# A change to a kernel

A Trainium2 kernel in raw Bass. Each change is traced through the code before it is run; then its result is given, and at the end why.

## The inputs

From the reference program:

~~~python
D_MODEL = 1024
BATCH = 1
SEQ = 256
DEPTH = 1
MLA_HEADS = 8
MLA_NOPE_DIM = 64
MLA_ROPE_DIM = 32
MLA_V_DIM = 64
MLA_Q_RANK = 256
MLA_KV_RANK = 128
MLA_WIDTH = MLA_HEADS * MLA_V_DIM
MOBA_HEADS = 8
MOBA_HEAD_DIM = 64
MOBA_WIDTH = MOBA_HEADS * MOBA_HEAD_DIM
MOBA_BLOCK = 256
MOBA_TOPK = 3
MOBA_Q_CHUNK = 16
ATTN_Q_BLOCK = 128
ROPE_THETA = 10000.0
EPS = 1e-6
N_BRANCHES = 2
IN_SIZES = (MLA_Q_RANK, MLA_KV_RANK, MLA_ROPE_DIM, MLA_WIDTH,
            MOBA_WIDTH, MOBA_WIDTH, MOBA_WIDTH, MOBA_WIDTH, N_BRANCHES * D_MODEL)
D_IN = MLA_Q_RANK + MLA_KV_RANK + MLA_ROPE_DIM + MLA_WIDTH + 4 * MOBA_WIDTH + N_BRANCHES * D_MODEL
DEPTH_2 = 2
N_MIXERS = 2
N_NSA_LAYERS = (DEPTH_2 + 1) // 2
N_DIFF_LAYERS = DEPTH_2 // 2
HEAD_DIM = 64
ROPE_DIM = HEAD_DIM // 4
ROPE_THETA_2 = 500000.0
NSA_HEADS = D_MODEL // HEAD_DIM
NSA_GROUPS = 4
NSA_HPG = NSA_HEADS // NSA_GROUPS
CMP_BLOCK = 32
CMP_STRIDE = 16
CMP_HIDDEN = 2 * HEAD_DIM
SEL_BLOCK = 64
SEL_TOPK = 16
def setup_inputs(seed=0):
    out = dict(first_inputs(seed))
    for name, value in second_inputs(seed + 1).items():
        if name != "x":
            out[name + "_2"] = value
    return out
def setup_inputs(seed=0):
    import zlib
    import numpy as np
    out = dict(_drawn_inputs(seed))
    spreads = {}
    factors = {'b_ada': 4.206,
     'g_post': 3.764,
     'g_q_lat': 8.0,
     'g_kv_lat': 4.502,
     'b_merge': 8.0,
     'ln_mix_g_2': 8.0,
     'ln_mlp_g_2': 2.907,
     'b_ada_2': 2.736,
     'nsa_b_gate_2': 8.0,
     'nsa_q_gain_2': 8.0,
     'nsa_k_gain_2': 8.0,
     'nsa_pe_k_2': 8.0,
     'nsa_pe_v_2': 3.619,
     'diff_q_gain_2': 8.0,
     'diff_k_gain_2': 8.0,
     'diff_lk1_2': 3.637,
     'diff_lq2_2': 8.0,
     'diff_lk2_2': 8.0,
     'diff_subln_g_2': 173.413}
    for name, (base, spread) in spreads.items():
        noise = np.random.default_rng([zlib.crc32(name.encode()), seed]).standard_normal(out[name].shape)
        drawn = base * np.exp(spread * noise) if base else spread * noise
        out[name] = __import__('jax').numpy.asarray(drawn.astype(out[name].dtype))
    for name, factor in factors.items():
        out[name] = (out[name] * factor).astype(out[name].dtype)
    return out
~~~

## The kernel

This version passes the check below. Parts that the changes do not touch are left out, as marked.

~~~python
from contextlib import ExitStack
import math
import numpy as np
import concourse.bass as bass
from concourse import mybir
from concourse.alu_op_type import AluOpType as ALU
ACT = mybir.ActivationFunctionType
AX = mybir.AxisListType
F32 = mybir.dt.float32
F32R = mybir.dt.float32r
I32 = mybir.dt.int32
P = 128
S = 256
M = S // P
D = 1024
# ... lines 16 to 22 left out
PARTS = 3
# ... lines 24 to 31 left out
        self.chunks = []
# ... lines 33 to 40 left out
        self.turned = {"act": 0, "dve": 0}
# ... lines 42 to 52 left out
    def pair(self, stage, weight, kt, c0, n, lhs="hT", lhs0=0, T=False, key=None):
        spec = dict(stage=stage, lhs=lhs, lhs0=lhs0, n=n, T=T, key=c0 if key is None else key, parts=[])
        for k0 in range(0, kt, 4):
# ... lines 56 to 63 left out
    def work(self, stage, n, by="both"):
# ... lines 65 to 76 left out
def make_plan():
# ... lines 78 to 85 left out
    for name, c0 in (("z_mla", 416), ("z_mb", 2464)):
# ... lines 87 to 94 left out
    for layer, (first, n_first, mix_out) in enumerate((("nsa_in", 2608, "nsa_out"), ("diff_in", 3072, "diff_out"))):
# ... lines 96 to 101 left out
        for n0 in (0, 512):
            p.pair("mlp_out%d" % layer, "mlp_out%d" % layer, 32, n0, 512, lhs="hidT")
    for stage, n, by in (
            ("cols", 1, "dve"), ("x0", 4, "act"), ("latT", 2, "dve"), ("mbqT", 2, "both"), ("mbkT", 2, "both"),
# ... lines 106 to 112 stand in the diff
    p.unit0, p.pt0, u, t = {}, {}, 0, 0
    for name, n, nt in (("mb", 8, 8), ("mla", 8, 8), ("sel", 16, 16), ("win", 16, 16), ("diff", 16, 8)):
# ... lines 115 to 126 left out
    for q, (c, k, nk, k_w) in enumerate(p.parts):
        stage = next(p.jobs[2 * i]["stage"] for i, last in enumerate(p.last_part) if q <= last)
        key = next(p.jobs[2 * i]["key"] for i, last in enumerate(p.last_part) if q <= last)
        roots = stage.startswith("mlp_in") or (stage, key) in (("diff_in", 1024), ("diff_in", 2048))
        who = "pool" if q % 2 and not roots else "dve"
        n_low[who] += 1
        p.low_by.append(who)
        p.low_count.append(n_low[who])
# ... lines 135 to 142 left out
    def first_part(stage, key=0):
# ... lines 144 to 156 left out
    after = {}
# ... lines 158 to 161 left out
        after.setdefault(late[0] if late else max(fit, default=0), []).append(h)
    at, moved = 0, {}
    for h in range(8, 60):
        at = max(at, next(c for c, hs in after.items() if h in hs))
        if 2 * ATT_PIECES[0] <= h < 2 * ATT_PIECES[-1] + 2 + ADA_RING:
# ... lines 167 to 173 stand in the diff
    return p
def build(nc, t_in, out):
    plan = make_plan()
    jobs, works = plan.jobs, plan.works
    with ExitStack() as ctx:
# ... lines 179 to 184 left out
        sem = Named()
        bank = [ctx.enter_context(nc.psum_tensor("bank%d" % i, [P, 512], F32)) for i in range(8)]
# ... lines 187 to 193 left out
        A_ACT, A_QK, A_B = 9312, 24 * S, 2 * D
# ... lines 195 to 197 left out
        qk = region[:, A_ACT:A_ACT + A_QK].rearrange("p (a s) -> p a s", s=S)
        scrB = region[:, A_ACT + A_QK:]
# ... lines 200 to 203 left out
        scrA = sb("scratch_a", [P, M, D])
# ... lines 205 to 227 left out
        ss = sb("sum_squares", [P, 160])
        rstd = ss
        half_neg = sb("minus_half", [P, 64])
        stat = sb("stat", [P, 128])
        q_gain, k_gain = tiny[:, 0:64], tiny[:, 64:256].rearrange("p (a d) -> p a d", d=64)
# ... lines 233 to 256 left out
        nsa = act[:, 0:5216].rearrange("p (m n) -> p m n", m=M)
        q_rot = act[:, 5216:7264].rearrange("p (m n) -> p m n", m=M)
        k_dup = act[:, 7264:9312].rearrange("p (m a g c d) -> p m a g c d", m=M, a=2, g=4, c=2)
        kv_dup = q_rot.rearrange("p m (a g c d) -> p m a g c d", a=2, g=4, c=2)
        qcT, qrT, kselT, kwinT = qk[:, 0:8, :], qk[:, 8:16, :], qk[:, 16:20, :], qk[:, 20:24, :]
# ... lines 262 to 269 left out
        w_c1 = [v.rearrange("p (t n) -> p t n", n=P) for v in
                (act[:, 7264:9312], qk[:, 8:16, :].rearrange("p a s -> p (a s)"))]
        blockV = scrB[:, 0:1024].rearrange("p (f h d) -> p f h d", f=2, h=8)
        pcT = scrB[:, 1024:1536].rearrange("p (m f q) -> p m f q", m=M, f=2)
        pc = scrB[:, 1536:2016].rearrange("p (m n) -> p m n", m=M)
# ... lines 275 to 280 stand in the diff
        operand = {"hT": hT, "latT": latT, "hidT": hidT}
        def slot(c):
            w, k0, kt, c0, n = plan.chunks[c]
# ... lines 284 to 290 left out
        for name, src, i in (("nsa_in", "nsa_w_in_2", 0), ("nsa_out", "nsa_w_out_2", 0), ("diff_in", "diff_w_in_2", 0),
                             ("diff_out", "diff_w_out_2", 0), ("ck1", "nsa_w_ck1_2", 0), ("cv1", "nsa_w_cv1_2", 0),
                             ("mlp_in0", "w_mlp_in_2", 0), ("mlp_in1", "w_mlp_in_2", 1),
                             ("mlp_out0", "w_mlp_out_2", 0), ("mlp_out1", "w_mlp_out_2", 1)):
            weights[name] = t_in[src][i].rearrange("(t p) n -> p t n", p=P)
        ada2 = [t_in["w_ada_2"][i].rearrange("(t p) n -> p t n", p=P) for i in range(2)]
        def ada_slot(h):
            if h < ADA_FIRST:
                return region[:, 1024 + SLOT * h:1024 + SLOT * (h + 1)].rearrange("p (k n) -> p k n", k=4)
            return ada_ring[:, h % 2]
        def ada_arrived(h):
            return ("ada_first%d" % h, 16) if h < ADA_FIRST else ("ada_in%d" % (h % 2), 16 * ((h - ADA_FIRST) // 2 + 1))
        def piece_source(n):
            w, layer, c0 = plan.pieces[n]
            return (weights["w_ada"] if w == "w_ada" else ada2[layer]), c0
# ... lines 306 to 326 left out
        def turned(eng, stage):
            for who in ("act", "dve"):
                eng.wait_ge(sem["turned_" + who], plan.turned_after[stage][who])
# ... lines 330 to 333 left out
        def pair_copied(eng, stage, key):
            name, value = plan.job_free[2 * plan.pair_at[(stage, key)] + 1]
            eng.wait_ge(sem[name], value)
        pair_of = [p for p, q in enumerate(plan.last_part) for _ in range(q - (plan.last_part[p - 1] if p else -1))]
        def stage_parts(stage, key=None, a=None, b=None):
            return [q for q, p in enumerate(pair_of) if jobs[2 * p]["stage"] == stage and
                    (key is None or jobs[2 * p]["key"] == key)][a:b]
        def beside_parts(name, step):
            parts = {"mb": stage_parts("z_mla") + stage_parts("z_mb"), "mla": stage_parts("merge")}.get(name, [])
# ... lines 343 to 345 left out
        NORM_X = ["x0", "x1", "x2", "x3", "x4"]
# ... lines 347 to 352 stand in the diff
                        t_in["g_q_lat"][0], t_in["g_kv_lat"][0], t_in["diff_subln_g_2"][0]):
# ... lines 354 to 359 stand in the diff
                r += 16
            for layer in range(2):
                for half_ in range(2):
                    q = 32 * layer + 16 * half_
                    sp.dma_start(vec_rows2[q:q + 16, :], t_in["b_ada_2"][layer, 3072 * half_:3072 * half_ + 2048]
                                .rearrange("(r n) -> r n", n=P)).then_inc(sem["rows_in"], 16)
            for kind, n in plan.loads:
                if kind == "w":
                    w, k0, kt, c0, cn = plan.chunks[n]
                    if n >= RING:
                        for name, value in plan.chunk_free[n - RING].items():
                            sp.wait_ge(sem[name], value)
                    sp.dma_start(slot(n), weights[w][:, k0:k0 + kt, c0:c0 + cn]).then_inc(
                        sem["chunk_in%d" % (n % RING)], 16)
                else:
# ... lines 375 to 385 stand in the diff
            sp.wait_ge(sem["stored"], 16 * M)
        @block.tensor
        def _(pe):
# ... lines 389 to 405 left out
            def run_part(q):
                c, _, nk, k_w = plan.parts[q]
# ... lines 408 to 437 left out
            def run_stage(*which, after=None):
                for k, q in enumerate(stage_parts(*which)):
                    if after is not None and pair_of[q] == pair_of[stage_parts(*which)[0]]:
                        name, value = after(k)
                        pe.wait_ge(sem[name], value)
                    run_part(q)
# ... lines 444 to 452 left out
            def turn(stage, src, n_tiles, ready=None, per=2, rows=P):
                for i in range(0, n_tiles, per):
                    w = works[stage] + i // per
                    b = work_bank(w)
                    for k in range(i, min(i + per, n_tiles)):
                        for m in range(M):
                            if ready is not None and m + (i > 0) * M < M and k == i:
                                pe.wait_ge(sem[ready], m + 1)
                            s = src(k, m)
                            o = (k - i) * S + m * P
                            mm = pe.transpose(b[0:s.shape[-1], o:o + P], s, ident[:, :])
                    mm.then_inc(sem["work_ready"], 1)
# ... lines 465 to 491 left out
            def attention(name, heads, q, kk, v, d=64, comps=1):
                u0 = plan.unit0[name]
                for i in range(heads + 2):
                    if i < heads:
                        for c in range(comps):
                            scores(name, comps * i + c, q(i, c), kk(i, c))
                    one, two = beside_parts(name, i)
                    for q_ in one:
                        run_part(q_)
                    if 1 <= i <= heads:
                        turn_probs(name, i - 1, u0 + comps * (i - 1))
                    for q_ in two:
                        run_part(q_)
                    n = ATT_PIECES[0] + (i + heads * (name == "win")) // DT
                    if name in ("sel", "win") and i < heads and i % DT == 1 and n > ATT_PIECES[0]:
                        reduce_piece(n - 1)
                    if i >= 2:
                        values(name, i - 2, v(i - 2), d)
# ... lines 510 to 541 left out
            for n, (a, name) in enumerate(((1, "w_o_moba"), (0, "w_o_mla"))):
# ... lines 543 to 550 left out
                run_stage(name, after=low_of("uT", 2 * n))
            pe.wait_ge(sem["y_ready"], 4)
            turn("yT", lambda k, m: y_rows[:, m, k * P:(k + 1) * P], DT)
            run_stage("w_out", after=low_of("yT"))
# ... lines 555 to 561 stand in the diff
                    w = works["cmpin"] + 2 * a + i
                    b = work_bank(w)
                    for g in range(2):
                        for m in range(M):
# ... lines 566 to 572 stand in the diff
                w1 = w_c1[a]
                w = works["hid"] + a
                b = work_bank(w)
                for t in range(16):
                    h, i0 = t // 8, t // 8
# ... lines 578 to 584 stand in the diff
            pe.matmul(b[0:60, 0:64], hid[:, 0, :], w_c2[:, 0, :], start=True, stop=True).then_inc(sem["work_ready"], 1)
            pe.wait_ge(sem["hid_ready"], 1)
            b = work_bank(works["kv_cmp"] + 1)
            for f in range(2):
# ... lines 589 to 604 stand in the diff
                for odd in range(2):
                    b = work_bank(works["cmpS"] + 2 * m + odd)
                    lo = 64 * odd
                    for h in range(8):
# ... lines 609 to 615 stand in the diff
                for f in range(2):
                    mm = pe.transpose(b[0:120, f * P:(f + 1) * P], pc[:, m, 120 * f:120 * (f + 1)], ident[:, :])
                mm.then_inc(sem["work_ready"], 1)
            for m in range(M):
                pe.wait_ge(sem["turned_act"], plan.work_free[works["cmpT"] + m][1])
                pe.wait_ge(sem["turned_dve"], plan.work_free[works["kv_cmp"] + 1][1])
                for f in range(2):
                    b = work_bank(works["cmpO"] + 2 * m + f)
                    pe.matmul(b[:, :], pcT[0:120, m, f, :], blockV[0:120, f].rearrange("p h d -> p (h d)"),
# ... lines 625 to 634 stand in the diff
            pe.wait_ge(sem["o_rows_done"], 1)
            turn("o1T", lambda k, m: scrA[:, m, k * P:(k + 1) * P], DT)
            reduce_piece(ATT_PIECES[-1])
            run_stage("nsa_out", after=low_of("o1T"))
# ... lines 639 to 671 left out
        SS = {"x0": 0, "lat": 2, "y": 6, "x1": 8, "nsa": 10, "kc": 58, "x2": 59, "x3": 61, "diff": 63,
              "sub": 127, "x4": 143, "y2": 145}
        @block.scalar
        def _(act_e):
            e = act_e
            e.wait_ge(sem["turned_dve"], 1)
            e.activation(stat[:, 0:16], cols[:, 0:16], ACT.Sigmoid).then_inc(sem["sig_c"], 1)
            def turn_out(stage, i, put):
                w = works[stage] + i
                if w % 2 == 0:
                    e.wait_ge(sem["work_ready"], w + 1)
                    put(i, bank[4 + w % 2]).then_inc(sem["turned_act"], 1)
            def plain(dst, rows=P):
                def put(i, b):
                    return e.activation(dst[0:rows, 2 * i:2 * i + 2, :].rearrange("p a s -> p (a s)"),
                                        b[0:rows, :], ACT.Copy)
                return put
# ... lines 689 to 702 left out
            def split_high(q):
# ... lines 704 to 707 left out
                if q >= PARTS:
                    e.wait_ge(sem["part_done"], q - PARTS + 1)
                src, n = part_words(q)
                e.activation(high[:, q % PARTS, 0:n], src, ACT.Copy).then_inc(sem["high_ready"], 1)
# ... lines 712 to 717 left out
            def follow_stage(*which):
                for q in stage_parts(*which):
                    follow(q)
# ... lines 721 to 742 left out
            def take_job(j):
# ... lines 744 to 767 left out
                elif stage == "w_out":
                    e.activation(scrA[:, m, c0:c0 + n], b[:, 0:n], ACT.Copy).then_inc(sem["y_copied"], 1)
# ... lines 770 to 804 left out
            def attention(name, heads, comps=1):
                for i in range(heads + 2):
                    if name == "diff" and i >= 5:
                        sub_squares(i - 5)
                    if i < heads:
                        for c in range(comps):
                            exps(name, comps * i + c)
                    one, two = beside_parts(name, i)
                    for q in one:
                        follow(q)
                    if name == "mla" and i == heads:
                        copied(e, "merge")
                        e.activation(scrB[:, :], act[:, 832:2880], ACT.Sigmoid).then_inc(sem["z_sig"], 1)
                    if 1 <= i <= heads:
                        t = plan.pt0[name] + i - 1
                        e.wait_ge(sem["pt_ready"], t + 1)
                        if t >= 2:
                            e.wait_ge(sem["o_ready"], t - 1)
                        e.activation(probsT[:, t % 2, :], bank[6][:, 0:384], ACT.Copy).then_inc(sem["pt_taken"], 1)
                    for q in two:
                        follow(q)
# ... lines 826 to 837 left out
            e.wait_ge(sem["angles"], 1)
# ... lines 839 to 867 left out
            follow_stage("nsa_in", 1024)
# ... lines 869 to 898 stand in the diff
                e.activation(pcT[0:120, m].rearrange("p f q -> p (f q)"), bank[4 + w % 2][0:120, 0:256], ACT.Copy)\
# ... lines 900 to 909 stand in the diff
            follow_stage("mlp_in0")
            follow_stage("mlp_out0")
            norm_stage(3, "x_done2")
            for a in range(2):
# ... lines 914 to 916 left out
                for m in range(M):
                    e.activation((scrA[:, m, :], scrB[:, m * D:(m + 1) * D])[a], dif[:, m, a * D:(a + 1) * D],
                                 ACT.Square).then_inc(sem["diff_sq"], 1)
# ... lines 920 to 937 left out
        def _(pool):
# ... lines 939 to 957 left out
            e.memset(stat[:, 127:128], 0.0).then_inc(sem["masks_ready"], 1)
            def split_low(q):
                if q < len(plan.parts) and plan.low_by[q] == "pool":
                    e.wait_ge(sem["high_ready"], q + 1)
                    src, n = part_words(q)
                    e.tensor_tensor(low[:, q % PARTS, 0:n], src, high[:, q % PARTS, 0:n].bitcast(F32), ALU.subtract)\
                        .then_inc(sem["low_ready_pool"], 1)
            def follow_pairs(stage, keys):
                for key in keys:
                    for q in stage_parts(stage, key):
                        split_low(q + PARTS)
            def follow_stage(*stages):
                for q in range(len(plan.parts)):
                    if jobs[2 * pair_of[q]]["stage"] in stages:
                        split_low(q + PARTS)
            def root(name, groups, count, p=P):
                if count is not None:
                    e.wait_ge(sem["ss_" + name], count)
                for c, n, elements in groups:
                    chain(e.tensor_scalar(rstd[0:p, c:c + n], ss[0:p, c:c + n], 1.0 / elements, EPS, ALU.mult, ALU.add))
                for g, (c, n, _) in enumerate(groups):
                    e.tensor_tensor(rstd[0:p, c:c + n], rstd[0:p, c:c + n], half_neg[0:p, 0:n], ALU.pow)\
                        .then_inc(sem["rs_" + name], 1)
# ... lines 981 to 984 left out
            for dst, src in ((q_gain, t_in["nsa_q_gain_2"][0]), (tiny[:, 64:256], t_in["nsa_k_gain_2"].rearrange("l a d -> (l a d)")),
# ... lines 986 to 990 left out
                e.dma_start(dst, src.partition_broadcast(P)).then_inc(sem["tiny_in"], 16)
# ... lines 992 to 1005 left out
            root("x1", [(SS["x1"], 2, D)], 2)
            turned(e, "yT")
            for a, name in enumerate(("ck1", "cv1")):
                e.dma_start(w_c1[a], weights[name]).then_inc(sem["w_c1_in%d" % a], 16)
# ... lines 1010 to 1017 stand in the diff
            def square_hidden(layer):
# ... lines 1019 to 1041 left out
        def _(dve):
# ... lines 1043 to 1073 left out
            def half_piece(h):
                for k in range(4):
                    ada_tile(h // 2, 4 * (h % 2) + k)
            def piece_end(n):
                e.wait_ge(sem["piece_summed"], n + 1)
                use = piece_use(n)
                if use[0] == "col":
                    _, norm, part, c0, b0 = use
                    e.tensor_tensor(mod[:, norm, part, c0:c0 + 4], bank[3][:, 0:4], cols[:, b0:b0 + 4], ALU.add)\
                        .then_inc(sem["mod_taken"], 1)
                else:
# ... lines 1085 to 1087 left out
                    e.tensor_tensor(dst, bank[3][:, :], dst, ALU.add).then_inc(sem["mod_taken"], 1)
# ... lines 1089 to 1092 left out
            def turn_out(stage, i, put):
                w = works[stage] + i
                if w % 2 == 1:
                    e.wait_ge(sem["work_ready"], w + 1)
                    put(i, bank[5]).then_inc(sem["turned_dve"], 1)
            def plain(dst, rows=P):
                def put(i, b):
                    return e.tensor_copy(dst[0:rows, 2 * i:2 * i + 2, :].rearrange("p a s -> p (a s)"), b[0:rows, :])
                return put
# ... lines 1102 to 1147 left out
            def split_low(q):
                if q >= len(plan.parts) or plan.low_by[q] != "dve":
                    return
                e.wait_ge(sem["high_ready"], q + 1)
                src, n = part_words(q)
                e.tensor_tensor(low[:, q % PARTS, 0:n], src, high[:, q % PARTS, 0:n].bitcast(F32), ALU.subtract)\
                    .then_inc(sem["low_ready_dve"], 1)
# ... lines 1155 to 1165 left out
            def follow_stage(*which):
                for q in stage_parts(*which):
                    follow(q)
            def rope(x1, x2, c, s, o1, o2, tmp):
                e.tensor_tensor(tmp[0], x1, c, ALU.mult)
                e.tensor_tensor(tmp[1], x2, s, ALU.mult)
                e.tensor_tensor(tmp[2], x2, c, ALU.mult)
                chain(e.tensor_tensor(tmp[3], x1, s, ALU.mult))
                e.tensor_tensor(o1, tmp[0], tmp[1], ALU.subtract)
                return e.tensor_tensor(o2, tmp[2], tmp[3], ALU.add)
            def angles(kind, a, b, heads):
                return cs[:, :, kind, a:b].unsqueeze(2).to_broadcast([P, M, heads, b - a])
            def take_job(j):
                job = jobs[j]
                if job["stage"] == "w_out":
                    m, c0 = job["half"], job["c0"]
                    e.wait_ge(sem["y_copied"], 2 * (c0 // 512) + m + 1)
                    e.tensor_tensor(y_gated[:, m, c0:c0 + 512], scrA[:, m, c0:c0 + 512], gate[:, 0, c0:c0 + 512],
                                    ALU.mult).then_inc(sem["y_gated"], 1)
                if job["by"] == "dve":
# ... lines 1186 to 1197 left out
                    elif stage == "w_o_mla":
# ... lines 1199 to 1202 left out
                        e.tensor_tensor(y, y, t, ALU.add).then_inc(sem["y_ready"], 1)
# ... lines 1204 to 1222 left out
            def outputs(name, i):
# ... lines 1224 to 1226 left out
                if name == "diff":
                    e.wait_ge(sem["o_ready"], t + 1)
                    o = bank[7][:, r:r + 256].rearrange("p (m d) -> p m d", m=M)
                    e.tensor_copy(scrA[:, :, i * P:(i + 1) * P], o).then_inc(sem["o_taken"], 1)
# ... lines 1231 to 1242 left out
                else:
                    tmp = o_tmp[:, t % 2, :, :]
                    e.tensor_tensor(tmp, o, w, ALU.mult).then_inc(sem["o_taken"], 1)
# ... lines 1246 to 1248 left out
            def mla_rope_q():
                copied(e, "uq")
                tmp = [mla_tmp[:, i, 0:256].rearrange("p (m h d) -> p m h d", m=M, h=8) for i in range(4)]
# ... lines 1252 to 1254 left out
            def mla_rope_k():
                tmp = [mla_tmp[:, i, 0:32].rearrange("p (m d) -> p m d", m=M) for i in range(4)]
                r1, r2, c_, s_ = lat[:, :, 384:400], lat[:, :, 400:416], cs[:, :, 0, 0:16], cs[:, :, 1, 0:16]
# ... lines 1258 to 1263 left out
                e.tensor_tensor(v[:, :, :, 80:96], wide[2], wide[3], ALU.add).then_inc(sem["mla_roped"], 1)
            def gated(name):
                a = ("z_mla", "z_mb").index(name)
                e.wait_ge(sem["z_sig"], 1)
                e.wait_ge(sem["o_taken"], plan.pt0["mla" if a else "sel"])
# ... lines 1269 to 1292 left out
            def attention(name, heads, comps=1):
                for i in range(heads + 2):
                    if name == "diff" and i == 9:
                        norm_heads(0)
                    if i < heads:
                        for c in range(comps):
                            maxima(name, comps * i + c)
                        if comps == 2:
                            mix(i)
# ... lines 1302 to 1307 stand in the diff
                        n, k = ATT_PIECES[0] + (i + heads * (name == "win")) // DT, i % DT
                        ada_tile(n, k)
                        if k == 2 and n > ATT_PIECES[0]:
                            piece_end(n - 1)
                    if i >= 2:
                        outputs(name, i - 2)
# ... lines 1314 to 1353 left out
            e.tensor_scalar(trig[:, :, :, :], trig[:, :, :, :], LIMIT, -LIMIT, ALU.min, ALU.max)\
                .then_inc(sem["angles"], 1)
            chain(e.tensor_tensor(lam_tmp[:, :, :], lqk[:, 0:4:2, :], lqk[:, 1:4:2, :], ALU.mult))
            e.tensor_reduce(lam[:, 0:2], lam_tmp[:, :, :], AX.X, ALU.add).then_inc(sem["lam_sums"], 1)
            chain(e.tensor_scalar(q_gain, q_gain, HEAD_SCALE, None, ALU.mult))
            chain(e.tensor_scalar(dq_gain, dq_gain, HEAD_SCALE, None, ALU.mult))
            def mb_rope(a, stage):
                copied(e, stage)
                v = qk_mb[:, a].rearrange("p m (h d) -> p m h d", d=64)
                tmp = [rope_tmp[:, i, :].rearrange("p (m h d) -> p m h d", m=M, h=8) for i in range(4)]
                rope(v[:, :, :, 0:32], v[:, :, :, 32:64], angles(0, 16, 48, 8), angles(1, 16, 48, 8),
                     v[:, :, :, 0:32], v[:, :, :, 32:64], tmp).then_inc(sem["mb_roped"], 1)
# ... lines 1366 to 1400 left out
            for m in range(M):
                c = SS["y"] + m
                e.scalar_tensor_tensor(out=x[:, m, :], in0=y_gated[:, m, :], scalar=rstd[:, c:c + 1],
                                       in1=x[:, m, :], op0=ALU.mult, op1=ALU.add).then_inc(sem["x_done0"], 1)
            norm_stage(1)
            def scale_heads(v, c, heads, gain):
                r = rstd[:, c:c + heads].unsqueeze(2).to_broadcast([P, heads, 64])
                chain(e.tensor_tensor(v, v, r, ALU.mult))
                return e.tensor_tensor(v, v, gain.unsqueeze(1).to_broadcast([P, heads, 64]), ALU.mult)
# ... lines 1410 to 1417 left out
            for m in range(M):
                for c in range(2):
                    ins = e.tensor_copy(kv_dup[:, m, :, :, c, :].rearrange("p a g d -> p (a g) d"),
                                        nsa[:, m, 1024:1536].rearrange("p (b d) -> p b d", d=64))
            ins.then_inc(sem["kv_doubled"], 1)
            follow_stage("nsa_in", 2560)
            pair_copied(e, "nsa_in", 2560)
# ... lines 1425 to 1431 stand in the diff
                e.wait_ge(sem["work_ready"], w + 1)
                for half_ in range(2):
                    lo = 64 * half_
                    src = bank[4 + w % 2][lo:lo + 64, :].rearrange("p (g i t c) -> p g i t c", g=2, i=16, c=2)[:, :, :, :, half_]
                    for h in range(2):
                        for g in range(2):
                            pe0 = (C_PEK, C_PEV)[a] + 8 * h
# ... lines 1439 to 1452 stand in the diff
            e.wait_ge(sem["turned_dve"], plan.work_free[w][1])
            chain(e.tensor_tensor(k_cmp2[0:60, 0, :], k_cmp[0:60, :], k_cmp[0:60, :], ALU.mult))
            c = SS["kc"]
            e.tensor_reduce(ss[0:60, c:c + 1], k_cmp2[0:60, 0, :], AX.X, ALU.add).then_inc(sem["ss_kc"], 1)
            w = works["kv_cmp"] + 1
            e.wait_ge(sem["work_ready"], w + 1)
            for f in range(2):
# ... lines 1460 to 1466 stand in the diff
                e.tensor_reduce(ss[:, c:c + 16], scrA[:, m, :].rearrange("p (h d) -> p h d", d=64), AX.X, ALU.add)\
                    .then_inc(sem["ss_nsa_q"], 1)
            follow_stage("nsa_in", 1536, 0, 2)
# ... lines 1470 to 1475 left out
            for m in range(M):
                ins = scale_heads(nsa[:, m, 0:D].rearrange("p (h d) -> p h d", d=64), SS["nsa"] + 16 * m, 16, q_gain)
                if m:
# ... lines 1479 to 1491 stand in the diff
                p3 = pc[:, m, :].rearrange("p (h c) -> p h c", c=15)
# ... lines 1493 to 1499 left out
                chain(e.tensor_reduce(stat[:, 16 * m:16 * m + 16], p3, AX.X, ALU.max, negate=True))
                e.tensor_tensor(p3, p3, wide_h(stat[:, 16 * m:16 * m + 16], 15), ALU.add).then_inc(sem["pc_shifted"], 1)
            chain(e.tensor_copy(q_rot[:, :, :], nsa[:, :, 0:D]))
            v = q_rot.rearrange("p m (h d) -> p m h d", d=64)
            tmp = [k_dup_tmp[:, i, :].rearrange("p (m h d) -> p m h d", m=M, h=16) for i in range(4)]
# ... lines 1505 to 1516 stand in the diff
                e.wait_ge(sem["pc_exp"], m + 1)
                chain(e.tensor_reduce(s_, p3, AX.X, ALU.add))
                e.tensor_tensor(p3, p3, cmp_keep[:, m, :].unsqueeze(1).to_broadcast([P, 16, 15]), ALU.mult)\
                    .then_inc(sem["pc_ready"], 1)
# ... lines 1521 to 1541 stand in the diff
                    e.wait_ge(sem["work_ready"], w + 1)
                    s_ = stat[:, 32 + 16 * m + 8 * f:40 + 16 * m + 8 * f].unsqueeze(2).to_broadcast([P, 8, 64])
                    e.tensor_tensor(o_rows[:, m, 512 * f:512 * f + 512].rearrange("p (h d) -> p h d", d=64),
                                    bank[4 + w % 2][:, :].rearrange("p (h d) -> p h d", d=64), s_, ALU.mult)\
# ... lines 1546 to 1556 stand in the diff
            norm_stage(2)
            follow_stage("mlp_in0")
            follow_stage("mlp_out0")
            norm_stage(3)
            tmp = [scrA[:, 1, 256 * i:256 * i + 256].rearrange("p (m h d) -> p m h d", m=M, h=16) for i in range(4)]
            def diff_squares(a):
                for m in range(M):
                    e.wait_ge(sem["diff_sq"], 2 * a + m + 1)
                    src = scrA[:, m, :] if a == 0 else scrB[:, m * D:(m + 1) * D]
# ... lines 1566 to 1572 left out
            def diff_rope(a):
                v = dif[:, :, a * D:(a + 1) * D].rearrange("p m (h d) -> p m h d", d=64)
                rope(v[:, :, :, 0:8], v[:, :, :, 8:16], angles(0, 48, 56, 16), angles(1, 48, 56, 16),
                     v[:, :, :, 0:8], v[:, :, :, 8:16], tmp).then_inc(sem["dqk_roped"], 1)
# ... lines 1577 to 1629 left out
~~~

## The check

Each version is built for the chip and then run in the instruction-level simulator with its race detector on. The run must end, and the outputs must be finite and agree with the reference within bounds. A version can fail by a data race, a semaphore race, a deadlock, NaN or inf, wrong values, a read of memory that it has not written, or a refusal by the build. The simulator fills memory that was never written with NaN and refuses most reads of bytes that still belong to an earlier tile.

## Change 1, to the kernel above

~~~diff
--- before.py
+++ after.py
@@ -106,7 +106,7 @@
             ("mb", 8, "units"), ("mlaT", 8, "both"), ("mla", 8, "units"), ("uT", 4, "dve"), ("yT", 4, "dve"),
             ("x1", 4, "act"), ("cmpin", 4, "dve"), ("hid", 2, "dve"), ("kv_cmp", 2, "dve"), ("kcT", 1, "dve"),
             ("qcT", 4, "both"), ("cmpS", 4, "dve"), ("cmpT", 2, "act"), ("cmpO", 4, "dve"), ("qrT", 4, "both"),
-            ("kT", 4, "both"), ("sel", 16, "units"), ("win", 16, "units"), ("o1T", 4, "dve"), ("x2", 4, "act"),
+            ("kT0", 2, "both"), ("sel", 16, "units"), ("kT1", 2, "both"), ("win", 16, "units"), ("o1T", 4, "dve"), ("x2", 4, "act"),
             ("x3", 4, "act"), ("dqT", 4, "both"), ("dkT", 4, "both"), ("diff", 16, "units"), ("o2T", 4, "dve"),
             ("x4", 4, "act")):
         p.work(stage, n, by)
@@ -167,7 +167,7 @@
             at = p.parts[first_part("nsa_out")][0] + RING - 1
         moved.setdefault(at, []).append(h)
     after = moved
-    p.loads = [("ada", h) for h in range(8)]
+    p.loads = [("ada", h) for h in range(2, 8)]
     for c in range(len(p.chunks)):
         p.loads.append(("w", c))
         p.loads += [("ada", h) for h in after.get(c, [])]
@@ -275,6 +275,7 @@
         o_rows = scrA
         k_dup_tmp = scrA[:, 0, :].rearrange("p (a n) -> p a n", a=4)
         o_tmp = scrB[:, 0:256].rearrange("p (a m d) -> p a m d", a=2, m=M)
+        k_squares = [act[:, 7776:8288], act[:, 8800:9312]]
         dif = act[:, 0:6144].rearrange("p (m n) -> p m n", m=M)
         dqT, dkT = qk[:, 0:8, :], qk[:, 8:16, :]
         whole = probs[:, :, :].rearrange("p a n -> p (a n)").rearrange("p (a n) -> p a n", n=512)
@@ -347,6 +348,11 @@
         block = ctx.enter_context(nc.Block())
         @block.sync
         def _(sp):
+            def half_piece(h):
+                src, c0 = piece_source(h // 2)
+                k = 4 * (h % 2)
+                sp.dma_start(ada_slot(h), src[:, k:k + 4, c0:c0 + 512]).then_inc(sem[ada_arrived(h)[0]], 16)
+            half_piece(0)
             r = 0
             for src in (t_in["c"][0], t_in["c_2"][0], t_in["g_pre"][0], t_in["b_ada"][0, 0:2048],
                         t_in["ln_mix_g_2"].rearrange("a n -> (a n)"), t_in["ln_mlp_g_2"].rearrange("a n -> (a n)"),
@@ -354,6 +360,7 @@
                 n = src.shape[0] // P
                 sp.dma_start(vec_rows[r:r + n, :], src.rearrange("(r n) -> r n", n=P)).then_inc(sem["rows_in"], 16)
                 r += n
+            half_piece(1)
             for name in ("nsa_pe_k_2", "nsa_pe_v_2"):
                 sp.dma_start(vec_rows[r:r + 16, :], t_in[name][0].rearrange("(r a) d -> r (a d)", a=2))\
                     .then_inc(sem["rows_in"], 16)
@@ -375,11 +382,9 @@
                     if n == 4:
                         sp.dma_start(x[:, :, :], t_in["x"][0].rearrange("(m p) n -> p m n", p=P))\
                             .then_inc(sem["x_in"], 16)
-                    src, c0 = piece_source(n // 2)
                     if n >= ADA_FIRST + ADA_RING:
                         sp.wait_ge(sem["ada_used"], n - ADA_RING + 1)
-                    k = 4 * (n % 2)
-                    sp.dma_start(ada_slot(n), src[:, k:k + 4, c0:c0 + 512]).then_inc(sem[ada_arrived(n)[0]], 16)
+                    half_piece(n)
             for m in range(M):
                 sp.wait_ge(sem["x_done4"], m + 1)
                 sp.dma_start(out[0, m * P:(m + 1) * P, :], x[:, m, :]).then_inc(sem["stored"], 16)
@@ -555,7 +560,7 @@
             norm_turn(1)
             run_stage("nsa_in", 1024, after=split_x(1))
             run_stage("nsa_in", 2560)
-            run_stage("nsa_in", 0, 0, 2)
+            run_stage("nsa_in", 0, 0, 3)
             for a in range(2):
                 pe.wait_ge(sem["kv_doubled"], 1)
                 for i in range(2):
@@ -566,7 +571,8 @@
                             mm = pe.transpose(b[:, g * S + m * P:g * S + (m + 1) * P],
                                               kv_dup[:, m, a, 2 * i + g].rearrange("p c d -> p (c d)"), ident[:, :])
                     mm.then_inc(sem["work_ready"], 1)
-            run_stage("nsa_in", 0, 2, 4)
+            run_stage("nsa_in", 0, 3, 4)
+            run_stage("nsa_in", 512, 0, 2)
             for a in range(2):
                 pe.wait_ge(sem["turned_dve"], plan.work_free[works["cmpin"] + 2 * a + 1][1])
                 pe.wait_ge(sem["w_c1_in%d" % a], 16)
@@ -578,7 +584,7 @@
                     mm = pe.matmul(b[:, 0:60], w1[:, t, :], z_blk[:, a, h, :, i0:i0 + 15, t % 8],
                                    start=t == 0, stop=t == 15)
                 mm.then_inc(sem["work_ready"], 1)
-            run_stage("nsa_in", 512, 0, 2)
+            run_stage("nsa_in", 512, 2, 3)
             pe.wait_ge(sem["turned_dve"], plan.work_free[works["hid"]][1])
             pe.wait_ge(sem["w_c2_in"], 32)
             b = work_bank(works["kv_cmp"])
@@ -589,16 +595,17 @@
                 mm = pe.matmul(b[0:120, f * 64:(f + 1) * 64], hid_rep[:, f].rearrange("p g r c -> p (g r c)"),
                                w_c2[:, 1, :], start=True, stop=True)
             mm.then_inc(sem["work_ready"], 1)
-            run_stage("nsa_in", 512, 2, 4)
-            run_stage("nsa_in", 1536, 0, 2)
+            run_stage("nsa_in", 512, 3, 4)
+            run_stage("nsa_in", 1536, 0, 3)
             pe.wait_ge(sem["k_cmp_ready"], 1)
             b = work_bank(works["kcT"])
             pe.transpose(b[:, 0:60], k_cmp2[0:60].rearrange("p a d -> p (a d)"), ident[0:60, 0:60])\
                 .then_inc(sem["work_ready"], 1)
-            run_stage("nsa_in", 1536, 2, 4)
+            run_stage("nsa_in", 1536, 3, 4)
+            run_stage("nsa_in", 2048, 0, 1)
             pe.wait_ge(sem["q_normed"], 1)
             turn("qcT", lambda k, m: nsa[:, m, k * P:(k + 1) * P], 8)
-            run_stage("nsa_in", 2048, 0, 2)
+            run_stage("nsa_in", 2048, 1, 3)
             turned(pe, "kcT")
             turned(pe, "qcT")
             for m in range(M):
@@ -609,7 +616,7 @@
                         mm = pe.matmul(b[:, 15 * h:15 * h + 15], qcT[lo:lo + 64, h, m * P:(m + 1) * P],
                                        kcT[lo:lo + 64, 15 * (h // 2):15 * (h // 2) + 15], start=True, stop=True)
                     mm.then_inc(sem["work_ready"], 1)
-            run_stage("nsa_in", 2048, 2, 4)
+            run_stage("nsa_in", 2048, 3, 4)
             for m in range(M):
                 pe.wait_ge(sem["pc_ready"], m + 1)
                 b = work_bank(works["cmpT"] + m)
@@ -625,10 +632,10 @@
                               start=True, stop=True).then_inc(sem["work_ready"], 1)
             pe.wait_ge(sem["q_roped"], 1)
             turn("qrT", lambda k, m: q_rot[:, m, k * P:(k + 1) * P], 8)
-            pe.wait_ge(sem["k_doubled"], 1)
-            turn("kT", lambda k, m: k_dup[:, m, k // 4, k % 4].rearrange("p c d -> p (c d)"), 8)
-            turned(pe, "kT")
-            for name, kT, v0 in (("sel", kselT, 1792), ("win", kwinT, 2304)):
+            for a, (name, kT, v0) in enumerate((("sel", kselT, 1792), ("win", kwinT, 2304))):
+                pe.wait_ge(sem["k_doubled"], a + 1)
+                turn("kT%d" % a, lambda k, m: k_dup[:, m, a, k].rearrange("p c d -> p (c d)"), 4)
+                turned(pe, "kT%d" % a)
                 attention(name, 16, lambda h, c: half(qrT, h),
                           lambda h, c: kT[64 * (h % 2):64 * (h % 2) + 64, h // 4, :],
                           lambda h: (lambda a: nsa[:, a, v0 + 64 * (h // 4):v0 + 64 * (h // 4) + 64]))
@@ -869,30 +876,33 @@
             follow_stage("nsa_in", 2560)
             e.wait_ge(sem["gl_biased"], 2)
             e.activation(nsa[:, :, 2560:2608], nsa[:, :, 2560:2608], ACT.Sigmoid).then_inc(sem["gl_ready"], 1)
+            def key_squares(b_):
+                pair_copied(e, "nsa_in", 1536 + 512 * b_)
+                e.activation(k_squares[b_].rearrange("p (m n) -> p m n", m=M),
+                             nsa[:, :, 1536 + 512 * b_:1792 + 512 * b_], ACT.Square).then_inc(sem["nsa_k_sq"], 1)
             follow_stage("nsa_in", 0)
+            follow_stage("nsa_in", 512, 0, 2)
             for a in range(2):
                 e.wait_ge(sem["work_ready"], works["hid"] + a + 1)
                 if a:
                     e.wait_ge(sem["turned_dve"], plan.work_free[works["hid"]][1])
                 e.activation(stat[:, 64:124], bank[4 + (works["hid"] + a) % 2][:, 0:60], ACT.Sigmoid)\
                     .then_inc(sem["hid_sig"], 1)
-            follow_stage("nsa_in", 512)
+            follow_stage("nsa_in", 512, 2, 4)
             pair_copied(e, "nsa_in", 512)
             for m in range(M):
                 e.activation(scrA[:, m, :], nsa[:, m, 0:D], ACT.Square).then_inc(sem["nsa_q_sq"], 1)
             follow_stage("nsa_in", 1536)
+            key_squares(0)
+            follow_stage("nsa_in", 2048, 0, 1)
             for i in range(4):
                 turn_out("qcT", i, plain(qcT))
-            follow_stage("nsa_in", 2048, 0, 2)
+            follow_stage("nsa_in", 2048, 1, 3)
             for m in range(M):
                 e.wait_ge(sem["pc_shifted"], m + 1)
                 e.activation(pc[:, m, :], pc[:, m, :], ACT.Exp).then_inc(sem["pc_exp"], 1)
-            follow_stage("nsa_in", 2048, 2, 4)
-            pair_copied(e, "nsa_in", 2048)
-            for m in range(M):
-                src = nsa[:, m, 1536:2560].rearrange("p (a n) -> p a n", a=2)[:, :, 0:256]
-                e.activation(act[:, 7264 + 512 * m:7776 + 512 * m].rearrange("p (a n) -> p a n", a=2), src,
-                             ACT.Square).then_inc(sem["nsa_k_sq"], 1)
+            follow_stage("nsa_in", 2048, 3, 4)
+            key_squares(1)
             for m in range(M):
                 w = works["cmpT"] + m
                 e.wait_ge(sem["work_ready"], w + 1)
@@ -900,10 +910,10 @@
                     .then_inc(sem["turned_act"], 1)
             for i in range(4):
                 turn_out("qrT", i, plain(qrT))
-            for i in range(4):
-                turn_out("kT", i, plain(qk[:, 16:24, :]))
-            attention("sel", 16)
-            attention("win", 16)
+            for a, name in enumerate(("sel", "win")):
+                for i in range(2):
+                    turn_out("kT%d" % a, i, plain(qk[:, 16 + 4 * a:20 + 4 * a, :]))
+                attention(name, 16)
             high_tiles("o1T")
             follow_stage("nsa_out")
             norm_stage(2, "x_done1")
@@ -1010,8 +1020,13 @@
             follow_pairs("nsa_in", (1024, 2560, 0, 512))
             root("kc", [(SS["kc"], 1, 64)], 1, 60)
             root("nsa_q", [(SS["nsa"], 32, 64)], 2)
-            follow_pairs("nsa_in", (1536, 2048))
-            root("nsa_k", [(SS["nsa"] + 32, 16, 64)], 2)
+            follow_pairs("nsa_in", (1536,))
+            for q in stage_parts("nsa_in", 2048, 0, 1):
+                split_low(q + PARTS)
+            root("nsa_k0", [(SS["nsa"] + 32, 8, 64)], 1)
+            for q in stage_parts("nsa_in", 2048, 1, 4):
+                split_low(q + PARTS)
+            root("nsa_k1", [(SS["nsa"] + 40, 8, 64)], 1)
             follow_stage("nsa_out")
             e.wait_ge(sem["x_done1"], 2)
             e.dma_start(gate[:, 1, :], t_in["b_ada_2"][1, 5120:6144].partition_broadcast(P)).then_inc(sem["gate_in4"], 16)
@@ -1302,6 +1317,8 @@
                     one, two = beside_parts(name, i)
                     for q in one + two:
                         follow(q)
+                    if name == "sel" and i == 2:
+                        key_rope(1)
                     if name == "mb" and i in (1, 3):
                         (mla_rope_q if i == 1 else mla_rope_k)()
                     if name in ("sel", "win") and i < heads:
@@ -1425,7 +1442,27 @@
             for m in range(M):
                 gl = nsa[:, m, 2560:2608]
                 e.tensor_tensor(gl, gl, b_gate, ALU.add).then_inc(sem["gl_biased"], 1)
-            follow_stage("nsa_in", 0, 0, 2)
+            def key_sums(b_):
+                e.wait_ge(sem["nsa_k_sq"], b_ + 1)
+                c = SS["nsa"] + 32 + 8 * b_
+                e.tensor_reduce(ss[:, c:c + 8], k_squares[b_].rearrange("p (h d) -> p h d", d=64), AX.X, ALU.add)\
+                    .then_inc(sem["ss_nsa_k%d" % b_], 1)
+            def key_rope(b_):
+                e.wait_ge(sem["rs_nsa_k%d" % b_], 1)
+                c, k0 = SS["nsa"] + 32 + 8 * b_, 1536 + 512 * b_
+                v = nsa[:, :, k0:k0 + 256].rearrange("p m (h d) -> p m h d", d=64)
+                r = rstd[:, c:c + 8].rearrange("p (m h) -> p m h", m=M).unsqueeze(3).to_broadcast([P, M, 4, 64])
+                chain(e.tensor_tensor(v, v, r, ALU.mult))
+                chain(e.tensor_tensor(v, v, k_gain[:, 1 + b_, :].unsqueeze(1).unsqueeze(1).to_broadcast([P, M, 4, 64]),
+                                      ALU.mult))
+                t = (scrA[:, 0, 0:256], scrB[:, 512:768])[b_]
+                tmp = [t[:, 64 * i:64 * i + 64].rearrange("p (m h d) -> p m h d", m=M, h=4) for i in range(4)]
+                chain(rope(v[:, :, :, 0:8], v[:, :, :, 8:16], angles(0, 48, 56, 4), angles(1, 48, 56, 4),
+                           v[:, :, :, 0:8], v[:, :, :, 8:16], tmp))
+                for c_ in range(2):
+                    ins = e.tensor_copy(k_dup[:, :, b_, :, c_, :], v)
+                ins.then_inc(sem["k_doubled"], 1)
+            follow_stage("nsa_in", 0, 0, 3)
             for i in range(4):
                 w = works["cmpin"] + i
                 a, g0 = i // 2, 2 * (i % 2)
@@ -1439,14 +1476,15 @@
                             pos = cols[lo:lo + 64, pe0:pe0 + 8].unsqueeze(1).to_broadcast([64, 16, 8])
                             ins = e.tensor_tensor(z_blk[lo:lo + 64, a, h, g0 + g], src[:, g], pos, ALU.add)
                 ins.then_inc(sem["turned_dve"], 1)
-            follow_stage("nsa_in", 0, 2, 4)
+            follow_stage("nsa_in", 0, 3, 4)
+            follow_stage("nsa_in", 512, 0, 2)
             hidden_cmp(0)
             hidden_cmp(1)
             for f in range(2):
                 src = hid[:, 1, 30 * f:30 * f + 30].rearrange("p (g c) -> p g c", g=2)
                 ins = e.tensor_copy(hid_rep[:, f], src.unsqueeze(2).to_broadcast([P, 2, 4, 15]))
             ins.then_inc(sem["hid_ready"], 1)
-            follow_stage("nsa_in", 512, 0, 2)
+            follow_stage("nsa_in", 512, 2, 3)
             w = works["kv_cmp"]
             e.wait_ge(sem["work_ready"], w + 1)
             e.tensor_copy(k_cmp[0:60, :], bank[4 + w % 2][0:60, 0:64]).then_inc(sem["turned_dve"], 1)
@@ -1460,7 +1498,7 @@
                 src = bank[4 + w % 2][0:120, 64 * f:64 * f + 64].unsqueeze(1).to_broadcast([120, 8, 64])
                 ins = e.tensor_tensor(blockV[0:120, f], src, own[:, :].unsqueeze(2).to_broadcast([120, 8, 64]), ALU.mult)
             ins.then_inc(sem["turned_dve"], 1)
-            follow_stage("nsa_in", 512, 2, 4)
+            follow_stage("nsa_in", 512, 3, 4)
             for m in range(M):
                 e.wait_ge(sem["nsa_q_sq"], m + 1)
                 c = SS["nsa"] + 16 * m
@@ -1479,13 +1517,18 @@
                     ins.then_inc(sem["q_normed"], 1)
                 else:
                     chain(ins)
-            follow_stage("nsa_in", 1536, 2, 4)
+            follow_stage("nsa_in", 1536, 2, 3)
             w = works["kcT"]
             e.wait_ge(sem["work_ready"], w + 1)
             e.tensor_copy(kcT[:, :], bank[4 + w % 2][:, 0:60]).then_inc(sem["turned_dve"], 1)
+            follow_stage("nsa_in", 1536, 3, 4)
+            key_sums(0)
+            follow_stage("nsa_in", 2048, 0, 1)
             for i in range(4):
                 turn_out("qcT", i, plain(qcT))
-            follow_stage("nsa_in", 2048, 0, 2)
+            follow_stage("nsa_in", 2048, 1, 2)
+            key_rope(0)
+            follow_stage("nsa_in", 2048, 2, 3)
             e.wait_ge(sem["gl_ready"], 1)
             wide_h = lambda ap, n: ap.unsqueeze(2).to_broadcast([P, 16, n])
             for m in range(M):
@@ -1505,12 +1548,7 @@
             rope(v[:, :, :, 0:8], v[:, :, :, 8:16], angles(0, 48, 56, 16), angles(1, 48, 56, 16),
                  v[:, :, :, 0:8], v[:, :, :, 8:16], tmp).then_inc(sem["q_roped"], 1)
             e.wait_ge(sem["q_roped"], 1)
-            follow_stage("nsa_in", 2048, 2, 4)
-            for m in range(M):
-                e.wait_ge(sem["nsa_k_sq"], m + 1)
-                c = SS["nsa"] + 32 + 8 * m
-                e.tensor_reduce(ss[:, c:c + 8], act[:, 7264 + 512 * m:7776 + 512 * m].rearrange("p (h d) -> p h d", d=64),
-                                AX.X, ALU.add).then_inc(sem["ss_nsa_k"], 1)
+            follow_stage("nsa_in", 2048, 3, 4)
             for m in range(M):
                 p3 = pc[:, m, :].rearrange("p (h c) -> p h c", c=15)
                 s_ = stat[:, 32 + 16 * m:48 + 16 * m]
@@ -1521,21 +1559,7 @@
                 chain(e.reciprocal(s_, s_))
                 g = nsa[:, m, 2560:2608].rearrange("p (h b) -> p h b", b=3)[:, :, 0]
                 chain(e.tensor_tensor(s_, s_, g, ALU.mult))
-            e.wait_ge(sem["rs_nsa_k"], 1)
-            for b_, k0 in enumerate((1536, 2048)):
-                for m in range(M):
-                    v = nsa[:, m, k0:k0 + 256].rearrange("p (h d) -> p h d", d=64)
-                    chain(scale_heads(v, SS["nsa"] + 32 + 8 * m + 4 * b_, 4, k_gain[:, 1 + b_, :]))
-                v = nsa[:, :, k0:k0 + 256].rearrange("p m (h d) -> p m h d", d=64)
-                tmp = [k_dup_tmp[:, i, 0:64].rearrange("p (m h d) -> p m h d", m=M, h=4) for i in range(4)]
-                chain(rope(v[:, :, :, 0:8], v[:, :, :, 8:16], angles(0, 48, 56, 4), angles(1, 48, 56, 4),
-                           v[:, :, :, 0:8], v[:, :, :, 8:16], tmp))
-            for b_, k0 in enumerate((1536, 2048)):
-                for m in range(M):
-                    for c_ in range(2):
-                        ins = e.tensor_copy(k_dup[:, m, b_, :, c_, :],
-                                            nsa[:, m, k0:k0 + 256].rearrange("p (h d) -> p h d", d=64))
-            ins.then_inc(sem["k_doubled"], 1)
+            key_sums(1)
             for m in range(M):
                 for f in range(2):
                     w = works["cmpO"] + 2 * m + f
@@ -1546,11 +1570,10 @@
                         .then_inc(sem["turned_dve"], 1)
             for i in range(4):
                 turn_out("qrT", i, plain(qrT))
-            for i in range(4):
-                turn_out("kT", i, plain(qk[:, 16:24, :]))
-            attention("sel", 16)
-            attention("win", 16)
-            e.memset(stat[:, 126:127], 0.0).then_inc(sem["o_rows_done"], 1)
+            for a, name in enumerate(("sel", "win")):
+                for i in range(2):
+                    turn_out("kT%d" % a, i, plain(qk[:, 16 + 4 * a:20 + 4 * a, :]))
+                attention(name, 16)
             low_tiles("o1T")
             piece_end(ATT_PIECES[-1])
             follow_stage("nsa_out")
~~~

### Trace

1. Hunks in order.
- Plan: stage `kT` (4 works) becomes `kT0` (2) before `sel` and `kT1` (2) after it.
- `p.loads` starts at half piece 2; SP issues 0 and 1 itself among the `rows_in` loads, through a helper `half_piece`.
- New `k_squares`: act[7776:8288] and act[8800:9312].
- PE: `nsa_in` parts are redistributed between the small stages; the key transposes go per branch, with waits on `k_doubled` at 1 and 2.
- ACT: `key_squares(0)` and `key_squares(1)`, part order, `kT0`/`kT1` evacuation.
- Pool: `root("nsa_k")` becomes `nsa_k0` and `nsa_k1`.
- DVE: `key_sums`, `key_rope` (temporaries in scrA[0:256] and scrB[512:768]), part order, `kT0`/`kT1`; the `memset(stat[:, 126:127], 0.0)` with its `o_rows_done` increment is removed.

2. SP. `half_piece(0)` writes region[1024:1024+SLOT] and increments `ada_first0` by 16, as `ada_arrived(0)` names it, given that ADA_FIRST covers half 0. Half 1 likewise. The loop then covers 2 to 7 and the later ones, so each half is loaded once. `n == 4` still triggers the x load. The ring wait on `ada_used` stays before the call for n >= ADA_FIRST + ADA_RING. Nothing is lost or doubled.

3. Does `k_squares` collide with `k_dup` or `w_c1[0]`? `k_dup` is (m a g c d) from 7264 with m stride 1024 and a stride 512: m0a0 7264:7776, m0a1 7776:8288, m1a0 8288:8800, m1a1 8800:9312. The squares sit in the two a=1 pieces, and `key_rope(0)` writes only the a=0 pieces. `w_c1[0]` is act[7264:9312], read by the `hid` matmuls. ACT waits `work_ready` at `works["hid"] + a + 1` for both a before `key_squares(0)`, so those reads have completed. `key_rope(1)` writes a=1 after `key_sums(1)` on the same engine and after `rs_nsa_k1`. This closes.

4. Shapes and statistics. The square of [P,2,256] is summed as 8 heads, in order (m h). Columns are 10+32 = 42:50 for b=0 and 50:58 for b=1; `kc` is at 58. `r` is rstd[c:c+8] viewed as (m h), broadcast to [P,2,4,64], which matches `v`. The copy into `k_dup[:, :, b_, :, c_, :]` is [P,2,4,64] on both sides. Each root has one group and increments `rs_nsa_k0` or `rs_nsa_k1` once; DVE waits for 1. All agree.

5. Temporaries. scrA[0:256] holds old q squares; DVE has reduced them and used the resulting `rs_nsa_q` scaling before `key_rope(0)`. scrB[512:768] lies inside `blockV`, which PE reads for `cmpO`. DVE waits `work_ready` for each `cmpO` work before reaching the `sel` attention, so `key_rope(1)` at i == 2 follows those reads. `o_tmp` is scrB[0:256] and is disjoint. `key_rope(0)` and the later q rope share scrA on DVE, with the k rope's last instruction chained.

6. Could the reordered parts deadlock, with PARTS = 3? PE runs key 0 parts 0..2, then `cmpin`; DVE follows parts 0..2, then takes `cmpin`. PE then runs 0p3, 512p0, 512p1. The low for 512p1 comes from the follow of 0p2 (+3), already issued. `hid` comes next; ACT has followed 0 and 512p0..1 and then waits `hid`. 512p2's low comes from 0p3's follow. PE reaches `kcT` after 1536p2, and DVE copies it after following 1536p2. PE then runs 1536p3 and 2048p0 and waits `q_normed`, which DVE signals before 1536p2. No cycle here.

7. Pool and the first key root. After 1536, Pool handles 2048p0+3 = 2048p3, whose high ACT makes in its follow of 2048p0. Pool then waits `ss_nsa_k0`, given by `key_sums(0)`, which needs only `key_squares(0)`, which follows ACT's part of 1536. DVE waits `rs_nsa_k0` after 2048p1; PE's 2048p1 and p2 have lows from the follows of 1536p2 and 1536p3. `rs_nsa_k1` needs `key_squares(1)` after 2048p3. No cycle.

8. Key transposes. `turn("kT0", ..., 4)` makes 2 works. Evacuation writes qk[16:20] = `kselT`; `kT1` writes qk[20:24] = `kwinT`, which `sel` does not read. PE waits `k_doubled` >= 1 for a=0 and >= 2 for a=1; both increments come from DVE in order, the second inside `sel` step 2. PE needs it only after `sel`. Each pair of works has one even and one odd number, so ACT and DVE each take one. The plan bodies that number `units` stages are left out; an even count of 2 keeps the later parity as before.

9. The removed block. Before the change, DVE ended `attention("win", 16)` with `e.memset(stat[:, 126:127], 0.0).then_inc(sem["o_rows_done"], 1)`. Is its waiter also gone? The last PE hunk ends at the attention lambda, and the next kernel line is untouched: `pe.wait_ge(sem["o_rows_done"], 1)`, followed by `turn("o1T", ...)`, `reduce_piece(ATT_PIECES[-1])` and `run_stage("nsa_out", ...)`. No added line increments `o_rows_done`; the added DVE loop ends in `attention(name, 16)` and goes straight to `low_tiles("o1T")`.

10. Could a left-out line raise it instead? The tail of `outputs` is left out. An increment there on an ordinary head would have let the old wait of 1 pass before all o_rows were final; one placed on the last head alone would have made the memset redundant. The memset's destination stat[126] is a throwaway, so it existed to carry this signal. The printed lines contain no other producer, and the value stays 0.

11. Consequence. PE stops before `o1T`. DVE's `piece_end(ATT_PIECES[-1])` waits `piece_summed`, which comes from the `reduce_piece` behind the stopped wait. ACT and DVE need `o1T` work that is never produced, SP never gets `x_done4`, and no store is issued. The Trainium skill's hang page ("Debugging Trainium Hangs") lists an unsatisfiable semaphore wait as a usual cause of a hang.

12. Weighing. The data moves in steps 2 to 8 close, `key_rope(1)`'s scrB temporary being the riskiest and closed by the `cmpO` waits. The missing `o_rows_done` increment applies on every schedule and nothing found earlier precedes it. The forecast is that the kernel hangs with PE waiting on `o_rows_done`.

Verdict before the run: it deadlocks (chance of passing: 4 in 100).

### Result

The version deadlocked.

~~~text
DeadlockException: Deadlock detected!
simulate(): machine quiescent with 17 timeline(s) still parked — deadlock:
  core 0 I-269: parked on SemWait { wait: SyncWait { sync_type: semaphore, id: 115, ant_name: Some("low_ready_pool"), wait_mode: sem_ge_imm, wait_value: Some(44), wait_reg: None }, receive_overhead_ns: 0 }
  core 0 I-2739: parked on SemWait { wait: SyncWait { sync_type: semaphore, id: 152, ant_name: Some("o_rows_done"), wait_mode: sem_ge_imm, wait_value: Some(1), wait_reg: None }, receive_overhead_ns: 12 }
  core 0 I-6949: parked on SemWait { wait: SyncWait { sync_type: semaphore, id: 120, ant_name: Some("work_ready"), wait_mode: sem_ge_imm, wait_value: Some(111), wait_reg: None }, receive_overhead_ns: 8 }
  core 0 I-7999: parked on SemWait { wait: SyncWait { sync_type: semaphore, id: 162, ant_name: Some("high_ready"), wait_mode: sem_ge_imm, wait_value: Some(88), wait_reg: None }, receive_overhead_ns: 35 }
  core 0 I-9801: parked on SemWait { wait: SyncWait { sync_type: semaphore, id: 171, ant_name: Some("turned_high"), wait_mode: sem_ge_imm, wait_value: Some(11), wait_reg: None }, receive_overhead_ns: 7 }
[cut]
~~~

## Trying a fix

Step 9 found it. The message shows I-2739 parked on `o_rows_done` at 1, the wait in front of `turn("o1T", ...)`. The waits on `work_ready` 111, `high_ready` 88, `low_ready_pool` 44 and `turned_high` 11 likely stand behind it. The message is cut.

~~~diff
--- before.py
+++ after.py
@@ -1575,4 +1575,5 @@
                     turn_out("kT%d" % a, i, plain(qk[:, 16 + 4 * a:20 + 4 * a, :]))
                 attention(name, 16)
+            e.memset(stat[:, 126:127], 0.0).then_inc(sem["o_rows_done"], 1)
             low_tiles("o1T")
             piece_end(ATT_PIECES[-1])
~~~

The restored DVE memset comes once, after both attention loops and before `low_tiles("o1T")`, so `o_rows_done` reaches 1 only behind the last output rows, as in the passing kernel. The simulator had already run to the end of the attention with the split keys and reported no race. What remains is a value error, or a fault behind `o1T`, which the hang hid; neither looks likely. Chance of passing: 90 in 100.

The patched version passed the check.

The run confirms that the restored increment ends the hang and that the new numbering of the works gives no wrong value or race in the simulator; the patched version was not run on a chip. The patch cures the fault, gives up none of the split of the key work, and adds no order beyond that of the passing kernel. The increment could instead ride on DVE's last write of the output rows, likely in the left-out tail of `outputs`. That the other parked waits stood behind PE's rests partly on left-out lines.

## Why change 1 failed

The deciding rule is in the code: a wait for 1 on a counter that nothing raises never ends. Before the change, the throwaway memset behind `attention("win", 16)` in DVE's queue raised that counter, and its place told PE that the output rows of both branches were written. A chip would hang too: the Trainium skill's page "Debugging Trainium Hangs" names unsatisfiable semaphore waits as a usual cause.

The trace in hindsight. Step 9 decided it, by pairing the deleted memset with the PE wait that stays. The recount agrees: the squares at 7776:8288 and 8800:9312 match the a=1 pieces of `k_dup`, the statistics use columns 42:50 and 50:58 with `kc` at 58, and part offsets of 3 give 512p1, 512p2 and 2048p3. Step 11 names `piece_end`, but `low_tiles("o1T")` stands before it on DVE, consistent with the parked `turned_high`. Step 10 left open a producer in the unprinted tail of `outputs`; I-2739 settles that doubt. Step 8's parity of the `units` stages rested on left-out lines. The first run shows no earlier stop in steps 6 and 7, and the patched version keeps that part order and passes.

To carry over. When a change deletes lines, list each deleted `then_inc`, look for every wait of the same name on any engine, and see whether the increments that remain still reach its value; a throwaway `memset` may exist only to carry that signal.
